# A change to a kernel

A Trainium2 kernel in raw Bass. Each change is traced through the code before it is run; then its result is given, and at the end why.

## The inputs

From the reference program:

~~~python
D_MODEL = 1024
BATCH = 1
SEQ = 256
DEPTH = 1
CHUNK = 64
ATTN_HEADS = 8
ATTN_KV_HEADS = 2
HEAD_DIM = 64
ATTN_WIDTH = ATTN_HEADS * HEAD_DIM
KV_WIDTH = ATTN_KV_HEADS * HEAD_DIM
ATTN_SCALE = HEAD_DIM ** -0.5
IDX_HEADS = 4
IDX_DIM = 64
IDX_ROPE_DIM = 32
IDX_SCALE = (IDX_HEADS ** -0.5) * (IDX_DIM ** -0.5)
IDX_TOPK_MAX = 256
QUERY_BLOCK = 128
POOL_GROUPS = 4
POOL_WINDOWS = (2, 4, 8, 16)
POOL_WIDTH = 512
POOL_GROUP_DIM = POOL_WIDTH // POOL_GROUPS
N_EXPERTS = 32
TOP_K = 4
EXPERT_DIM = D_MODEL
SWIGLU_ALPHA = 1.702
SWIGLU_LIMIT = 7.0
EXPERT_BLOCK = 256
ROPE_THETA = 10000.0
NORM_EPS = 1e-6
IN_SPLITS = (ATTN_WIDTH, KV_WIDTH, KV_WIDTH, IDX_HEADS * IDX_DIM, IDX_DIM, IDX_HEADS, POOL_WIDTH, D_MODEL, D_MODEL)
IN_WIDTH = ATTN_WIDTH + 2 * KV_WIDTH + IDX_HEADS * IDX_DIM + IDX_DIM + IDX_HEADS + POOL_WIDTH + 2 * D_MODEL
kernel_name = "hybrid_dsa_pool_moe_block"
_drawn_inputs = setup_inputs
def setup_inputs(seed: int = 0) -> dict:
    key = jax.random.key(seed)
    ks = jax.random.split(key, 24)
    L = DEPTH
    def normal(k, shape, scale):
        return jax.random.normal(k, shape, jnp.float32) * scale
    x = normal(ks[0], (BATCH, SEQ, D_MODEL), 1.0)
    offsets = jax.random.randint(ks[1], (BATCH, 1), 0, 16, dtype=jnp.int32) * CHUNK
    positions = jnp.arange(SEQ, dtype=jnp.int32)[None, :] + offsets
    return {
        "x": x,
        "positions": positions,
        "norm1_g": 1.0 + normal(ks[2], (L, D_MODEL), 0.05),
        "w_in": normal(ks[3], (L, D_MODEL, IN_WIDTH), D_MODEL ** -0.5),
        "q_norm_g": 1.0 + normal(ks[4], (L, HEAD_DIM), 0.05),
        "k_norm_g": 1.0 + normal(ks[5], (L, HEAD_DIM), 0.05),
        "idx_k_norm_g": 1.0 + normal(ks[6], (L, IDX_DIM), 0.05),
        "idx_k_norm_b": normal(ks[7], (L, IDX_DIM), 0.05),
        "w_branch_attn": normal(ks[8], (L, ATTN_WIDTH, D_MODEL), ATTN_WIDTH ** -0.5),
        "pool_mix_w": normal(ks[9], (L, POOL_GROUPS, POOL_GROUP_DIM, POOL_GROUP_DIM), POOL_GROUP_DIM ** -0.5),
        "pool_scale": 1.0 + normal(ks[10], (L, POOL_WIDTH), 0.05),
        "w_branch_pool": normal(ks[11], (L, POOL_WIDTH, D_MODEL), POOL_WIDTH ** -0.5),
        "w_out": normal(ks[12], (L, D_MODEL, D_MODEL), D_MODEL ** -0.5),
        "norm2_g": 1.0 + normal(ks[13], (L, D_MODEL), 0.05),
        "router_w": normal(ks[14], (L, D_MODEL, N_EXPERTS), D_MODEL ** -0.5),
        "router_b": normal(ks[15], (L, N_EXPERTS), 0.01),
        "w_gate_up": normal(ks[16], (L, N_EXPERTS, D_MODEL, 2 * EXPERT_DIM), D_MODEL ** -0.5),
        "b_gate_up": normal(ks[17], (L, N_EXPERTS, 2 * EXPERT_DIM), 0.02),
        "w_down": normal(ks[18], (L, N_EXPERTS, EXPERT_DIM, D_MODEL), EXPERT_DIM ** -0.5),
        "b_down": normal(ks[19], (L, N_EXPERTS, D_MODEL), 0.02),
    }
def setup_inputs(seed=0):
    import zlib
    import numpy as np
    out = dict(_drawn_inputs(seed))
    spreads = {}
    factors = {'q_norm_g': 2.762, 'b_gate_up': 5.549, 'b_down': 6.459}
    for name, (base, spread) in spreads.items():
        noise = np.random.default_rng([zlib.crc32(name.encode()), seed]).standard_normal(out[name].shape)
        drawn = base * np.exp(spread * noise) if base else spread * noise
        out[name] = __import__('jax').numpy.asarray(drawn.astype(out[name].dtype))
    for name, factor in factors.items():
        out[name] = (out[name] * factor).astype(out[name].dtype)
    return out
~~~

## The kernel

This version passes the check below. Parts that the changes do not touch are left out, as marked.

~~~python
import concourse.bass as bass
from concourse import mybir
from contextlib import ExitStack
P = 128
SEQ = 256
D = 1024
NB = SEQ // P
KC = D // P
HEADS, KV, HD = 8, 2, 64
IH, ID, IROPE = 4, 64, 32
CHUNK = 64
N_SEL = 64
GROUPS, PW = 4, 512
WINDOWS = (2, 4, 8, 16)
E, TOPK = 32, 4
T = 64
PAIRS = E // 2
BANK = 512
C_Q, C_K, C_QI, C_KI, C_POOL, C_GA, C_GP = 0, 512, 768, 1024, 1092, 1604, 2628
IN_W = 3652
EPS = 1e-6
SCALE = HD ** -0.5
IDX_SCALE = (IH ** -0.5) * (ID ** -0.5)
ALPHA, LIMIT = 1.702, 7.0
K_IDENT, K_TRI, K_ONES, K_IOTA, K_INVF = 0, 128, 256, 384, 448
K_W = 480
R_QG, R_KG, R_IG, R_IB, R_RB = 0, 64, 128, 192, 256
R_W = 288
P_G1, P_PS, P_G2 = 0, 8, 12
P_W = 20
GU_SLOTS, DN_SLOTS = 8, 2
SLOTS = GU_SLOTS + DN_SLOTS
HALVES = 12
PRE_UNITS = 24
EARLY = 5
UW = 4096
HW = 2048
NEG_MASK = -3.0e38
REPL = -3.4e38
PAD = -3.39e38
BIG_RANK = 1.0e6
TWO_PI = 6.283185307179586
MAGIC = 12582912.0
# ... lines 44 to 49 left out
def block_kernel(nc, x_d, pos_d, w_in, w_a, w_b, w_out, mix_d, router_d, w_gu, w_dn, b_dn,
                 consts_d, bands_d, rows_d, cols_d, bgu_d, out_d):
    f32, i32 = mybir.dt.float32, mybir.dt.int32
    ALU = mybir.AluOpType
    ACT = mybir.ActivationFunctionType
    AX = mybir.AxisListType.X
    ctx = ExitStack()
    with ctx:
        def sb(name, width, dt=f32, parts=P):
            return ctx.enter_context(nc.sbuf_tensor(name, [parts, width], dt))
        def sem(name):
            return ctx.enter_context(nc.semaphore(name))
        def v3(ap, a):
            return ap.rearrange("p (a n) -> p a n", a=a)
        def v4(ap, a, b):
            return ap.rearrange("p (a b n) -> p a b n", a=a, b=b)
        slot = [sb(f"slot{s}", UW) for s in range(SLOTS)]
        gu_slot = [slot[s] for s in (0, 1, 6, 7, 2, 9, 3, 8)]
        dn_slot = [slot[4], slot[5]]
        half = [slot[s // 2][:, HW * (s % 2):HW * (s % 2) + HW] for s in range(HALVES)]
        kvx_t, q_t, pool_t = slot[6][:, 0:1160], slot[6][:, 1160:2184], slot[6][:, 2184:3208]
        kidup_t, kiT_t = slot[6][:, 3208:3464], slot[6][:, 3464:3720]
        ptb, rt_t = slot[7][:, 0:3072], slot[7][:, 3072:4096]
        qT_t, attnT_t, kqT_t = (slot[8][:, 1024 * j:1024 * j + 1024] for j in range(3))
# ... lines 74 to 77 left out
        selg1 = sb("selg1", 256)
# ... lines 79 to 87 left out
        cols = sb("cols", P_W)
        bgu_t = sb("bgu", E * KC * 2)
        small = sb("small", 256)
# ... lines 91 to 96 left out
        gat_t = sb("gates", NB * E)
# ... lines 98 to 104 left out
        hT = v3(hT_t[:, :], KC)
        siga, sigp = v3(siga_t[:, :], NB), v3(sigp_t[:, :], NB)
# ... lines 107 to 111 left out
        kidup = v3(kidup_t[:, :], NB)
        score, pen = v3(rt_t[:, 0:512], NB), v3(rt_t[:, 512:1024], NB)
        attnT = v3(attnT_t, 4)
        bands = v4(bands_t, GROUPS, 3)
        mixw = v3(mixw_t[:, :], GROUPS)
        relu = v3(rel, 4)
        att = [v3(rel, HEADS), v3(xn_t[:, :], HEADS)]
        PT = [ptb[:, 0:1024].rearrange("p (k h q) -> p k h q", k=1, h=HEADS),
              ptb[:, 1024:3072].rearrange("p (k h q) -> p k h q", k=2, h=HEADS)]
        work = v3(work_t, NB)
        mixedT, pooledT = v3(kqT_t, GROUPS), v3(pooledT_t, GROUPS)
# ... lines 123 to 133 left out
        bd_sb, gatesT = dsb[0:2 * E, 512:1024], consts[0:2 * E, K_TRI:K_TRI + SEQ]
        rw = v3(selgT[:, 0:KC * E], KC)
        bank = [ctx.enter_context(nc.psum_tensor(f"bank{j}", [P, BANK], f32)) for j in range(8)]
        PAIR_BANKS = [(0, 1), (2, 3), (4, 5)]
        TB = [bank[6], bank[7]]
        SUM = [[bank[4], bank[0]], [bank[5], bank[1]]]
        GB, DB, TU, XY, SB = bank[0:2], bank[2], [bank[3], bank[6]], bank[4:6], bank[7]
        unit_in = [sem(f"unit_in{s}") for s in range(HALVES)]
        unit_used = [sem(f"unit_used{s}") for s in range(HALVES)]
        gu_in = [sem(f"gu_in{s}") for s in range(GU_SLOTS)]
        gu_used = [sem(f"gu_used{s}") for s in range(GU_SLOTS)]
        dn_in = [sem(f"dn_in{j}") for j in range(DN_SLOTS)]
        dn_used = [sem(f"dn_used{j}") for j in range(DN_SLOTS)]
        bgu_in, g2_in, turned_ready, turned_read = sem("bgu_in"), sem("g2_in"), sem("turned_ready"), sem("turned_read")
        x_in = [sem("x_in0"), sem("x_in1")]
        ident_in, cols_in, small_in, late_in = sem("ident_in"), sem("cols_in"), sem("small_in"), sem("late_in")
        rw_in, bd_in = sem("rw_in"), sem("bd_in")
        dve_step = sem("dve_step")
        xn_ready = sem("xn_ready")
        t_ready = sem("t_ready")
        t_read = [sem("t_read0"), sem("t_read1")]
        job_ready, job_read = sem("job_ready"), sem("job_read")
# ... lines 156 to 178 left out
        JOBS = ["T0", "T1", "S", "X0", "X1", "Y0", "Y1", "Y2", "Y3"]
# ... lines 180 to 191 left out
        def gu_src(e, i):
            return w_gu[bass.ds(e * D + i * 2 * P, 2 * P), :].rearrange("(p k) n -> p (k n)", k=2)
        def dn_src(e, j):
            return w_dn[bass.ds(e * D + j * 4 * P, 4 * P), :].rearrange("(p k) n -> p (k n)", k=4)
        (TJ_X, TJ_K, TJ_QI, TJ_KI, TJ_L0, TJ_L1, TJ_Q, TJ_MIX, TJ_POOL, TJ_S0, TJ_S1,
         TJ_P0, TJ_P1, TJ_O, TJ_M, TJ_H2, TJ_R, TJ_RANK) = (
            0, 4, 5, 6, 7, 9, 11, 19, 23, 13, 15, 21, 25, 29, 31, ((35, 36), (38, 40)), (37, 41), (39, 42))
        BJ_WB, BJ_WA, BJ_WO = 8, 10, 12
        def short_read(eng, n):
            eng.wait_ge(t_read[0], (n + 1) // 2)
            eng.wait_ge(t_read[1], n // 2)
        LAST_OF_BRANCH = {17: 2 * (BJ_WB + NB), 19: 2 * (BJ_WA + NB), 23: 2 * (BJ_WO + NB)}
        block = ctx.enter_context(nc.Block())
        @block.sync
        def _(sp):
            sp.dma_start(x[:, 0, :], x_d[0:P, :]).then_inc(x_in[0], 16)
            def unit_free(u):
                if u < 16 and u % 2 == 1:
                    sp.wait_ge(job_ready, u + 1)
                elif u in LAST_OF_BRANCH:
                    sp.wait_ge(job_ready, LAST_OF_BRANCH[u])
                else:
                    sp.wait_ge(unit_used[u % HALVES], u // HALVES + 1 if u % 2 == 0 else 1)
            def pre_unit(u):
                s = u % HALVES
                if u >= HALVES:
                    unit_free(u - HALVES)
                src, w = pre_unit_src(u)
                k = 4 if u < 16 else 2
                sp.dma_start(v3(half[s][:, 0:w], k), src).then_inc(unit_in[s], 16)
            def load_gu(i, e):
                sp.dma_start(gu_slot[i][:, :], gu_src(e, i % 4)).then_inc(gu_in[i], 16)
            def load_dn(j, e):
                sp.dma_start(dn_slot[j][:, :], dn_src(e, j)).then_inc(dn_in[j], 16)
            def halves_used(s):
                for u in (2 * s, 2 * s + 1):
                    unit_free(HALVES + u)
            pre_unit(0)
            sp.dma_start(x[:, 1, :], x_d[P:2 * P, :]).then_inc(x_in[1], 16)
            for u in range(1, PRE_UNITS):
                pre_unit(u)
            for j in range(DN_SLOTS):
                sp.sem_inc(dn_in[j], 16)
            for s in range(2):
                halves_used(s)
                load_gu(s, 0)
            sp.wait_ge(t_ready, TJ_O + 2)
            load_gu(2, 0)
            load_gu(3, 0)
            halves_used(2)
            load_gu(4, 1)
            sp.wait_ge(job_ready, 2 * (BJ_WB + NB))
            load_gu(5, 1)
            halves_used(3)
            load_gu(6, 1)
            sp.wait_ge(job_ready, 2 * (BJ_WA + NB))
            load_gu(7, 1)
            for j in range(DN_SLOTS):
                halves_used(4 + j)
                load_dn(j, 0)
            def gates_a(expert, used, first=0, end=4):
                for i in range(first, end):
# ... lines 254 to 303 left out
        def _(pool_e):
# ... lines 305 to 312 left out
            for k in range(2):
                for m in range(2):
                    pool_e.dma_start(g2_t[64 * m:64 * m + 64, k:KC:2],
                                     cols_d[k:P:2, P_G2 + m:P_G2 + KC:2], allow_slow_non_contiguous=True).then_inc(g2_in, 16)
            pool_e.wait_ge(t_ready, TJ_M + 4)
            for h in range(2):
                pool_e.dma_start(bd_sb[E * h:E * h + E, :], b_dn[:, 512 * h:512 * h + 512]).then_inc(bd_in, 16)
            pool_e.wait_ge(merged_ready, NB)
            pool_e.dma_start(rw, router_d.rearrange("(k p) e -> p k e", p=P)).then_inc(rw_in, 16)
        @block.scalar
        def _(act):
# ... lines 324 to 338 left out
            def job(j, dst):
                for b in range(NB):
                    act.wait_ge(job_ready, 2 * j + b + 1)
                    n = groups[j][1]
                    src = bank[PAIR_BANKS[j % 3][b]][:, 0:n]
                    nc.scalar.activation(dst[:, b, :], src, ACT.Copy, scale=small[:, 128 + b:129 + b]).then_inc(job_read, 1)
            def gate_job(j, dst, half):
                for b in range(NB):
                    act.wait_ge(job_ready, 2 * j + b + 1)
                    src = bank[PAIR_BANKS[j % 3][b]][:, :]
                    nc.scalar.activation(dst[:, b, half * 512:half * 512 + 512], src, ACT.Sigmoid,
                                         scale=small[:, 128 + b:129 + b]).then_inc(job_read, 1)
            def tcopy(j, dst, n=BANK, func=ACT.Copy):
                act.wait_ge(t_ready, j + 1)
                src = TB[j % 2][:, 0:n]
                if len(dst.shape) == 3:
                    src = v3(src, dst.shape[1])
                if len(dst.shape) == 4:
                    src = v4(src, dst.shape[1], dst.shape[2])
                nc.scalar.activation(dst, src, func).then_inc(t_read[j % 2], 1)
# ... lines 359 to 362 left out
            root(140, 16, 3)
            job(3, pool)
            tcopy(TJ_K, kT.rearrange("p k (b t) -> p b k t", b=NB))
            tcopy(TJ_QI, qiT.rearrange("p k (b t) -> p b k t", b=NB))
            tcopy(TJ_KI, kiT_t[:, :], SEQ)
            for par in range(2):
                tcopy(TJ_L0 + par, relu[:, par::2, 0:P], 2 * P, ACT.Relu)
            act.wait_ge(relu_used, 1)
            for par in range(2):
                tcopy(TJ_L1 + par, relu[:, par::2, :], BANK, ACT.Relu)
            gate_job(4, siga, 0)
            for b in range(NB):
                tcopy(TJ_Q + b, qT[:, :, b * P:b * P + P])
            gate_job(5, siga, 1)
            for b in range(NB):
                act.wait_ge(att_masked, b + 1)
                for h in range(HEADS):
# ... lines 380 to 382 left out
                if b == 0:
                    for j in range(2):
                        tcopy(TJ_MIX + j, mixedT[:, 2 * j:2 * j + 2, :])
            gate_job(6, sigp, 0)
            tcopy(TJ_P0, PT[0][:, 0, 0:4, :])
            tcopy(TJ_P1, PT[1][:, 0, 0:4, :])
            tcopy(TJ_P1 + 2, PT[1][:, 1, 0:4, :])
            gate_job(7, sigp, 1)
            for b in range(NB):
                tcopy(TJ_O + b, attnT[:, :, b * P:b * P + P])
            for j in (0, 2):
# ... lines 394 to 439 left out
                nc.scalar.activation(x[:, b, 0:512], SUM[b][0][:, :], ACT.Copy).then_inc(out_ready[0], 1)
        @block.vector
        def _(dve):
            steps = [0]
            def step(ins):
                steps[0] += 1
                ins.then_inc(dve_step, 1)
                dve.wait_ge(dve_step, steps[0])
            V = nc.vector
# ... lines 449 to 534 left out
            scaled(q4, HEADS, 140, rows[:, R_QG:R_QG + HD])
            rope(q4, [q4], HEADS, 32, 1).then_inc(roped, 1)
            dve.wait_ge(roped, 4)
            for b in range(NB):
                nk = P * (b + 1)
                short_read(dve, (TJ_L0, TJ_L1)[b] + 2)
                step(V.tensor_scalar(score[:, b, 0:nk], relu[:, 0, 0:nk], wi3[:, b, 0:1], None, ALU.mult))
# ... lines 542 to 549 left out
                top = small[:, 196:204]
                src = score[:, b, 0:nk]
                for r in range(N_SEL // 8):
                    step(V.max(out=top, in_=src))
                    step(V.match_replace(out=work[:, b, 0:nk], in_to_replace=top, in_values=src, imm_value=REPL))
                    src = work[:, b, 0:nk]
                step(V.tensor_scalar(pen[:, b, 0:nk], work[:, b, 0:nk], -3.395e38, -1.0e30, ALU.is_gt, ALU.mult))
            for b in range(NB):
                nk = P * (b + 1)
                per = BANK // nk
                first = TJ_S0 if b == 0 else TJ_S1
                if b == 1:
                    dve.wait_ge(t_ready, TJ_X + 4)
                for j in range(HEADS // per):
                    dve.wait_ge(t_ready, first + j + 1)
                    h0 = 4 * (j // 2) + j % 2 if b == 1 else j
                    V.scalar_tensor_tensor(out=att[b][:, h0:h0 + 2 * per - 1:2, :], in0=v3(TB[(first + j) % 2][:, :], per),
                                           scalar=SCALE, in1=pen[:, b, 0:nk].unsqueeze(1).to_broadcast([P, per, nk]),
                                           op0=ALU.mult, op1=ALU.add).then_inc(t_read[(first + j) % 2], 1)
                short_read(dve, first + HEADS // per)
                mx = small[:, 156 + 8 * b:164 + 8 * b]
                step(V.tensor_reduce(out=mx, in_=att[b], op=ALU.max, axis=AX))
                V.tensor_scalar(mx, mx, -1.0, None, ALU.mult).then_inc(att_masked, 1)
            for b in range(NB):
                nk = P * (b + 1)
                sums = small[:, 172 + 8 * b:180 + 8 * b]
                dve.wait_ge(att_exp, 8 * (b + 1))
                step(V.reciprocal(sums, sums))
                V.tensor_tensor(att[b], att[b], sums.unsqueeze(2).to_broadcast([P, HEADS, nk]), ALU.mult).then_inc(prob_ready, 1)
            def tcopy(j, dst):
                dve.wait_ge(t_ready, j + 1)
                V.tensor_copy(dst, v3(TB[j % 2][:, :], 4)).then_inc(t_read[j % 2], 1)
            def take_pooled(j):
                dve.wait_ge(t_ready, TJ_POOL + j + 1)
                V.tensor_tensor(pooledT[:, 2 * j:2 * j + 2, :], v3(TB[(TJ_POOL + j) % 2][:, :], 2),
                                cols[:, P_PS + 2 * j:P_PS + 2 * j + 2].unsqueeze(2).to_broadcast([P, 2, SEQ]),
                                ALU.mult).then_inc(t_read[(TJ_POOL + j) % 2], 1)
            tcopy(TJ_P0 + 1, PT[0][:, 0, 4:8, :])
            for j in range(2):
                take_pooled(j)
            tcopy(TJ_P1 + 1, PT[1][:, 0, 4:8, :])
            tcopy(TJ_P1 + 3, PT[1][:, 1, 4:8, :])
            dve.wait_ge(job_read, 16)
            def gated(j0, b, gate):
                j = j0 + b
                for h in range(2):
                    dve.wait_ge(job_ready, 2 * j + 1 + h)
                    V.tensor_tensor(gate[:, b, 512 * h:512 * h + 512], bank[PAIR_BANKS[j % 3][h]][:, :],
                                    gate[:, b, 512 * h:512 * h + 512], ALU.mult).then_inc(job_read, 1)
            for b in range(NB):
                gated(BJ_WB, b, sigp)
# ... lines 601 to 614 left out
            def residual(b, h):
                j = BJ_WO + b
                dve.wait_ge(job_ready, 2 * j + 1 + h)
                V.tensor_tensor(x[:, b, 512 * h:512 * h + 512], bank[PAIR_BANKS[j % 3][h]][:, :],
                                x[:, b, 512 * h:512 * h + 512], ALU.add).then_inc(job_read, 1)
                dve.wait_ge(job_read, 2 * j + 1 + h)
                dve.sem_inc(x2_ready, 1)
# ... lines 622 to 762 left out
        def _(pe):
            MM = nc.tensor.matmul
# ... lines 765 to 778 left out
                    ins = nc.tensor.transpose(dst[:, k * P:k * P + P], s, ident)
                ins.then_inc(t_ready, 1)
            def unit(u):
                s = u % HALVES
                pe.wait_ge(unit_in[s], 16 * (u // HALVES + 1))
                return half[s]
            def free_unit(u, ins):
                ins.then_inc(unit_used[u % HALVES], 1)
            def free_banks(j):
                if j >= 3:
                    pe.wait_ge(job_read, 2 * (j - 2))
            def projection(j, between=None, under={}):
                free_banks(j)
                n = groups[j][1]
                for half in range(2):
                    u = 2 * j + half
                    w = v3(unit(u)[:, 0:4 * n], 4)
                    for b in range(NB):
                        for k in range(4):
                            kc = 4 * half + k
                            for call in under.get(8 * half + 4 * b + k, ()):
                                call()
                            ins = MM(bank[PAIR_BANKS[j % 3][b]][:, 0:n], hT[:, kc, b * P:b * P + P], w[:, k, :],
                                     start=kc == 0, stop=kc == KC - 1)
                            if between is not None and (half, b, k) == (0, 0, 1):
                                between()
                        if between is not None and (half, b) == (0, 0):
                            short_read(pe, TJ_X + 4)
                        if half == 0 and b == 1:
                            free_unit(u, ins)
                        if half == 1:
                            ins.then_inc(job_ready, 1)
            def branch(b, j0, u0, nk, lhs, between=()):
                j = j0 + b
                free_banks(j)
                for k in range(nk):
                    for at, call in between:
                        if k == at:
                            call()
                    u = u0 + k // 2
                    w = v3(unit(u)[:, :], 2)
                    for h in range(2):
                        ins = MM(bank[PAIR_BANKS[j % 3][h]][:, :], lhs[:, k, b * P:b * P + P], w[:, k % 2, 512 * h:512 * h + 512],
                                 start=k == 0, stop=k == nk - 1)
                        if k == nk - 1:
                            ins.then_inc(job_ready, 1)
                    if b == NB - 1 and k % 2 == 1 and k < nk - 1:
                        free_unit(u, ins)
            pe.wait_ge(ident_in, 16)
            def turn_x(b):
                pe.wait_ge(x_in[b], 16)
                for g in range(2):
# ... lines 831 to 852 left out
            def index_scores(b):
                short_read(pe, TJ_KI + 1)
                nk = P * (b + 1)
                j = (TJ_L0, TJ_L1)[b]
                dst = [t_job(j + par) for par in range(2)]
                for i in range(2):
                    for par in range(2):
                        r = 64 * par
                        ins = MM(dst[par][:, i * nk:i * nk + nk], qiT[r:r + 64, i, b * P:b * P + P], kiT_t[r:r + 64, 0:nk],
                                 start=True, stop=True)
                        if i == 1:
                            ins.then_inc(t_ready, 1)
            def turn_q(b):
                pe.wait_ge(roped, 4)
                transposes(TJ_Q + b, [qq[:, b, P * g:P * g + P] for g in range(4)])
            def scores(b, pair):
                short_read(pe, TJ_Q + 2)
                nk = P * (b + 1)
                per = BANK // nk
                j = (TJ_S0, TJ_S1)[b] + 2 * pair
                dst = [t_job(j + par) for par in range(2)]
                for i in range(per):
                    for par in range(2):
                        h = 4 * pair + par + 2 * i
                        r = 64 * par
                        ins = MM(dst[par][:, i * nk:i * nk + nk], qT[r:r + 64, h // 2, b * P:b * P + P], kT[r:r + 64, h // 4, 0:nk],
                                 start=True, stop=True)
                        if i == per - 1:
                            ins.then_inc(t_ready, 1)
            def turn_probs(b, kb, g):
                pe.wait_ge(prob_ready, b + 1)
                transposes((TJ_P0, TJ_P1)[b] + 2 * kb + g,
                           [att[b][:, 4 * g + i, kb * P:kb * P + P] for i in range(4)])
            def mix(j):
                pe.wait_ge(late_in, 32)
                pe.wait_ge(job_read, 8)
                dst = t_job(TJ_MIX + j)
                for i in range(2):
                    g = 2 * j + i
                    MM(dst[:, i * SEQ:i * SEQ + P], pool[:, 0, g * P:g * P + P], bands[:, g, 0, :], start=True, stop=True)
                    MM(dst[:, i * SEQ + P:(i + 1) * SEQ], pool[:, 0, g * P:g * P + P], bands[:, g, 1, :], start=True, stop=False)
                    ins = MM(dst[:, i * SEQ + P:(i + 1) * SEQ], pool[:, 1, g * P:g * P + P], bands[:, g, 2, :], start=False, stop=True)
                ins.then_inc(t_ready, 1)
            def pooled(j):
                short_read(pe, TJ_MIX + 2)
                dst = t_job(TJ_POOL + j)
                for i in range(2):
                    g = 2 * j + i
                    ins = MM(dst[:, i * SEQ:(i + 1) * SEQ], mixw[:, g, :], mixedT[:, g, :], start=True, stop=True)
                ins.then_inc(t_ready, 1)
            def attended(b):
                short_read(pe, TJ_P1 + 4)
                dst = t_job(TJ_O + b)
                for kv in range(KV):
                    for par in range(2):
                        for kb in range(b + 1):
                            h0 = 4 * kv + par
                            ins = MM(dst[64 * par:64 * par + 64, kv * 2 * P:(kv + 1) * 2 * P],
                                     kvqi[:, kb, P + 64 * kv:P + 64 * kv + 64], PT[b][:, kb, h0:h0 + 3:2, :],
                                     start=kb == 0, stop=kb == b)
                ins.then_inc(t_ready, 1)
            projection(4, under={2: [turn_k], 4: [turn_qi], 6: [turn_ki], 9: [lambda: index_scores(0)],
                                 12: [lambda: index_scores(1)]})
            projection(5, under={4: [lambda: turn_q(0)], 6: [lambda: turn_q(1)], 13: [lambda: scores(0, 0)]})
            projection(6, under={1: [lambda: scores(1, 0)], 4: [lambda: scores(1, 1)], 6: [lambda: mix(0)],
                                 8: [lambda: mix(1)]})
            projection(7, under={1: [lambda: turn_probs(0, 0, 0)], 3: [lambda: turn_probs(0, 0, 1)],
                                 5: [lambda: pooled(0)], 7: [lambda: pooled(1)],
                                 9: [lambda: turn_probs(1, 0, 0)], 11: [lambda: turn_probs(1, 0, 1)],
                                 13: [lambda: turn_probs(1, 1, 0)], 15: [lambda: turn_probs(1, 1, 1)]})
            short_read(pe, TJ_POOL + 2)
            branch(0, BJ_WB, 16, 4, pooledT, ((2, lambda: attended(0)), (3, lambda: attended(1))))
            branch(1, BJ_WB, 16, 4, pooledT)
            short_read(pe, TJ_O + 2)
            branch(0, BJ_WA, 18, 4, attnT)
            def turn_merged(b):
# ... lines 929 to 977 left out
            for h in range(2):
                for k in range(KC):
# ... lines 980 to 985 left out
                    if h == 1 and k == 6:
                        ranks(0)
                    u = 20 + k // 2
                    ins = MM(bank[PAIR_BANKS[(BJ_WO + 1) % 3][h]][:, :], hT[:, k, P:2 * P],
                             v3(unit(u)[:, :], 2)[:, k % 2, 512 * h:512 * h + 512], start=k == 0, stop=k == KC - 1)
                    if k == KC - 1:
                        ins.then_inc(job_ready, 1)
# ... lines 993 to 1168 left out
def kernel(**inputs):
# ... lines 1170 to 1176 left out
    cols = np.concatenate([a["norm1_g"].reshape(KC, P).T, a["pool_scale"].reshape(GROUPS, P).T,
                           a["norm2_g"].reshape(KC, P).T], axis=1)
# ... lines 1179 to 1189 left out
    args = [nc.dram_tensor(k, v.shape, mb.dt.from_np(v.dtype), kind="ExternalInput").ap() for k, v in arrays.items()]
    out = nc.dram_tensor("out_dram", (SEQ, D), mb.dt.float32, kind="ExternalOutput").ap()
# ... lines 1192 to 1195 left out
~~~

## The check

Each version is built for the chip and then run in the instruction-level simulator with its race detector on. The run must end, and the outputs must be finite and agree with the reference within bounds. A version can fail by a data race, a semaphore race, a deadlock, NaN or inf, wrong values, a read of memory that it has not written, or a refusal by the build. The simulator fills memory that was never written with NaN and refuses most reads of bytes that still belong to an earlier tile.

## Change 1, to the kernel above

~~~diff
--- before.py
+++ after.py
@@ -64,8 +64,8 @@
         def v4(ap, a, b):
             return ap.rearrange("p (a b n) -> p a b n", a=a, b=b)
         slot = [sb(f"slot{s}", UW) for s in range(SLOTS)]
-        gu_slot = [slot[s] for s in (0, 1, 6, 7, 2, 9, 3, 8)]
-        dn_slot = [slot[4], slot[5]]
+        gu_slot = [slot[s] for s in (0, 1, 6, 7, 3, 9, 4, 8)]
+        dn_slot = [slot[5], slot[2]]
         half = [slot[s // 2][:, HW * (s % 2):HW * (s % 2) + HW] for s in range(HALVES)]
         kvx_t, q_t, pool_t = slot[6][:, 0:1160], slot[6][:, 1160:2184], slot[6][:, 2184:3208]
         kidup_t, kiT_t = slot[6][:, 3208:3464], slot[6][:, 3464:3720]
@@ -112,6 +112,10 @@
         kidup = v3(kidup_t[:, :], NB)
         score, pen = v3(rt_t[:, 0:512], NB), v3(rt_t[:, 512:1024], NB)
         attnT = v3(attnT_t, 4)
+        s1, s2, s3, s4 = (v3(t, 4) for t in (ptb[:, 0:512], ptb[:, 512:1024], attnT_t[:, 0:512], attnT_t[:, 512:1024]))
+        a11, a12, a21, a22 = hT[:, 0:4, 0:P], hT[:, 4:8, 0:P], hT[:, 0:4, P:2 * P], hT[:, 4:8, P:2 * P]
+        gate_w = [[half[8], half[10], half[9], half[11]], [half[0], half[2], half[1], half[3]]]
+        t1_t, t2_t = half[4], half[5]
         bands = v4(bands_t, GROUPS, 3)
         mixw = v3(mixw_t[:, :], GROUPS)
         relu = v3(rel, 4)
@@ -134,18 +138,23 @@
         bd_sb, gatesT = dsb[0:2 * E, 512:1024], consts[0:2 * E, K_TRI:K_TRI + SEQ]
         rw = v3(selgT[:, 0:KC * E], KC)
         bank = [ctx.enter_context(nc.psum_tensor(f"bank{j}", [P, BANK], f32)) for j in range(8)]
-        PAIR_BANKS = [(0, 1), (2, 3), (4, 5)]
+        PAIR = [(0, 1), (2, 3), (4, 5), (0, 1), (4, 5), (0, 1), (2, 3), (4, 5), (0, 1), (2, 3)]
+        GATE_BANKS = [[bank[j] for j in (2, 3, 4, 5)], [bank[j] for j in (0, 1, 2, 3)]]
         TB = [bank[6], bank[7]]
         SUM = [[bank[4], bank[0]], [bank[5], bank[1]]]
         GB, DB, TU, XY, SB = bank[0:2], bank[2], [bank[3], bank[6]], bank[4:6], bank[7]
         unit_in = [sem(f"unit_in{s}") for s in range(HALVES)]
         unit_used = [sem(f"unit_used{s}") for s in range(HALVES)]
+        sums_ready, part_ready = sem("sums_ready"), [sem("part_ready0"), sem("part_ready1")]
+        prod_done, prod_read = sem("prod_done"), sem("prod_read")
+        p1_copied, gate_done = sem("p1_copied"), sem("gate_done")
         gu_in = [sem(f"gu_in{s}") for s in range(GU_SLOTS)]
         gu_used = [sem(f"gu_used{s}") for s in range(GU_SLOTS)]
         dn_in = [sem(f"dn_in{j}") for j in range(DN_SLOTS)]
         dn_used = [sem(f"dn_used{j}") for j in range(DN_SLOTS)]
         bgu_in, g2_in, turned_ready, turned_read = sem("bgu_in"), sem("g2_in"), sem("turned_ready"), sem("turned_read")
         x_in = [sem("x_in0"), sem("x_in1")]
+        filled = sem("filled")
         ident_in, cols_in, small_in, late_in = sem("ident_in"), sem("cols_in"), sem("small_in"), sem("late_in")
         rw_in, bd_in = sem("rw_in"), sem("bd_in")
         dve_step = sem("dve_step")
@@ -195,27 +204,36 @@
             return w_dn[bass.ds(e * D + j * 4 * P, 4 * P), :].rearrange("(p k) n -> p (k n)", k=4)
         (TJ_X, TJ_K, TJ_QI, TJ_KI, TJ_L0, TJ_L1, TJ_Q, TJ_MIX, TJ_POOL, TJ_S0, TJ_S1,
          TJ_P0, TJ_P1, TJ_O, TJ_M, TJ_H2, TJ_R, TJ_RANK) = (
-            0, 4, 5, 6, 7, 9, 11, 19, 23, 13, 15, 21, 25, 29, 31, ((35, 36), (38, 40)), (37, 41), (39, 42))
-        BJ_WB, BJ_WA, BJ_WO = 8, 10, 12
+            0, 4, 5, 6, 7, 9, 11, 19, 21, 13, 15, 23, 25, 29, 31, ((35, 36), (38, 40)), (37, 41), (39, 42))
+        BJ_WB, BJ_WA, BJ_WO = 4, 6, 8
         def short_read(eng, n):
             eng.wait_ge(t_read[0], (n + 1) // 2)
             eng.wait_ge(t_read[1], n // 2)
+        def half_of(u):
+            return u if u < HALVES else (0, 1, 2, 3, 6, 7, 8, 9, 10, 11, 4, 5)[u - HALVES]
+        N_PROD, N_SUM = 7, 7
         LAST_OF_BRANCH = {17: 2 * (BJ_WB + NB), 19: 2 * (BJ_WA + NB), 23: 2 * (BJ_WO + NB)}
         block = ctx.enter_context(nc.Block())
         @block.sync
         def _(sp):
             sp.dma_start(x[:, 0, :], x_d[0:P, :]).then_inc(x_in[0], 16)
             def unit_free(u):
-                if u < 16 and u % 2 == 1:
+                if u < 8 and u % 2 == 1:
                     sp.wait_ge(job_ready, u + 1)
+                elif u < 8:
+                    sp.wait_ge(unit_used[u], 1)
+                elif u < 16:
+                    sp.wait_ge(prod_done, N_PROD * (u // 4 - 1))
                 elif u in LAST_OF_BRANCH:
                     sp.wait_ge(job_ready, LAST_OF_BRANCH[u])
                 else:
-                    sp.wait_ge(unit_used[u % HALVES], u // HALVES + 1 if u % 2 == 0 else 1)
+                    sp.wait_ge(unit_used[half_of(u)], 2 if u in (16, 22) else 1)
             def pre_unit(u):
-                s = u % HALVES
-                if u >= HALVES:
-                    unit_free(u - HALVES)
+                s = half_of(u)
+                if u >= 22:
+                    sp.wait_ge(prod_done, N_PROD + 3)
+                elif u >= HALVES:
+                    unit_free(s)
                 src, w = pre_unit_src(u)
                 k = 4 if u < 16 else 2
                 sp.dma_start(v3(half[s][:, 0:w], k), src).then_inc(unit_in[s], 16)
@@ -223,9 +241,9 @@
                 sp.dma_start(gu_slot[i][:, :], gu_src(e, i % 4)).then_inc(gu_in[i], 16)
             def load_dn(j, e):
                 sp.dma_start(dn_slot[j][:, :], dn_src(e, j)).then_inc(dn_in[j], 16)
-            def halves_used(s):
-                for u in (2 * s, 2 * s + 1):
-                    unit_free(HALVES + u)
+            def units_used(u):
+                for i in range(2):
+                    unit_free(u + i)
             pre_unit(0)
             sp.dma_start(x[:, 1, :], x_d[P:2 * P, :]).then_inc(x_in[1], 16)
             for u in range(1, PRE_UNITS):
@@ -233,21 +251,21 @@
             for j in range(DN_SLOTS):
                 sp.sem_inc(dn_in[j], 16)
             for s in range(2):
-                halves_used(s)
+                units_used(12 + 2 * s)
                 load_gu(s, 0)
             sp.wait_ge(t_ready, TJ_O + 2)
             load_gu(2, 0)
             load_gu(3, 0)
-            halves_used(2)
+            units_used(16)
             load_gu(4, 1)
             sp.wait_ge(job_ready, 2 * (BJ_WB + NB))
             load_gu(5, 1)
-            halves_used(3)
+            units_used(18)
             load_gu(6, 1)
             sp.wait_ge(job_ready, 2 * (BJ_WA + NB))
             load_gu(7, 1)
             for j in range(DN_SLOTS):
-                halves_used(4 + j)
+                units_used(20 + 2 * j)
                 load_dn(j, 0)
             def gates_a(expert, used, first=0, end=4):
                 for i in range(first, end):
@@ -314,6 +332,24 @@
                 for m in range(2):
                     pool_e.dma_start(g2_t[64 * m:64 * m + 64, k:KC:2],
                                      cols_d[k:P:2, P_G2 + m:P_G2 + KC:2], allow_slow_non_contiguous=True).then_inc(g2_in, 16)
+            w11, w12, w21, w22 = gate_w[1]
+            parts = [0]
+            def part(out, a, b):
+                for c in range(0, HW, 512):
+                    parts[0] += 1
+                    nc.gpsimd.tensor_tensor(out[:, c:c + 512], a[:, c:c + 512], b[:, c:c + 512], ALU.subtract).then_inc(part_ready[1], 1)
+                pool_e.wait_ge(part_ready[1], parts[0])
+            pool_e.wait_ge(prod_done, 3)
+            pool_e.wait_ge(part_ready[0], 4)
+            pool_e.wait_ge(unit_in[0], 32)
+            pool_e.wait_ge(unit_in[2], 32)
+            part(t1_t, w12, w11)
+            pool_e.wait_ge(unit_in[3], 32)
+            part(t2_t, w22, t1_t)
+            part(w12, w22, w12)
+            pool_e.wait_ge(unit_in[1], 32)
+            pool_e.wait_ge(prod_done, N_PROD + 1)
+            part(w11, w21, t2_t)
             pool_e.wait_ge(t_ready, TJ_M + 4)
             for h in range(2):
                 pool_e.dma_start(bd_sb[E * h:E * h + E, :], b_dn[:, 512 * h:512 * h + 512]).then_inc(bd_in, 16)
@@ -340,14 +376,15 @@
                 for b in range(NB):
                     act.wait_ge(job_ready, 2 * j + b + 1)
                     n = groups[j][1]
-                    src = bank[PAIR_BANKS[j % 3][b]][:, 0:n]
+                    src = bank[PAIR[j][b]][:, 0:n]
                     nc.scalar.activation(dst[:, b, :], src, ACT.Copy, scale=small[:, 128 + b:129 + b]).then_inc(job_read, 1)
-            def gate_job(j, dst, half):
-                for b in range(NB):
-                    act.wait_ge(job_ready, 2 * j + b + 1)
-                    src = bank[PAIR_BANKS[j % 3][b]][:, :]
-                    nc.scalar.activation(dst[:, b, half * 512:half * 512 + 512], src, ACT.Sigmoid,
-                                         scale=small[:, 128 + b:129 + b]).then_inc(job_read, 1)
+            def copy_p1(g, gate):
+                act.wait_ge(prod_done, N_PROD * g + 1)
+                nc.scalar.activation(gate[:, 0, 0:512], GATE_BANKS[g][0][:, :], ACT.Copy).then_inc(p1_copied, 1)
+            def gate_rest(g, gate, b, half, count):
+                act.wait_ge(prod_read, N_SUM * g + count)
+                t = gate[:, b, 512 * half:512 * half + 512]
+                nc.scalar.activation(t, t, ACT.Sigmoid, scale=small[:, 128 + b:129 + b]).then_inc(gate_done, 1)
             def tcopy(j, dst, n=BANK, func=ACT.Copy):
                 act.wait_ge(t_ready, j + 1)
                 src = TB[j % 2][:, 0:n]
@@ -363,6 +400,7 @@
             root(140, 16, 3)
             job(3, pool)
             tcopy(TJ_K, kT.rearrange("p k (b t) -> p b k t", b=NB))
+            copy_p1(0, siga)
             tcopy(TJ_QI, qiT.rearrange("p k (b t) -> p b k t", b=NB))
             tcopy(TJ_KI, kiT_t[:, :], SEQ)
             for par in range(2):
@@ -370,10 +408,13 @@
             act.wait_ge(relu_used, 1)
             for par in range(2):
                 tcopy(TJ_L1 + par, relu[:, par::2, :], BANK, ACT.Relu)
-            gate_job(4, siga, 0)
             for b in range(NB):
                 tcopy(TJ_Q + b, qT[:, :, b * P:b * P + P])
-            gate_job(5, siga, 1)
+            gate_rest(0, siga, 0, 0, 4)
+            gate_rest(0, siga, 0, 1, 5)
+            gate_rest(0, siga, 1, 1, 6)
+            gate_rest(0, siga, 1, 0, 7)
+            copy_p1(1, sigp)
             for b in range(NB):
                 act.wait_ge(att_masked, b + 1)
                 for h in range(HEADS):
@@ -383,11 +424,13 @@
                 if b == 0:
                     for j in range(2):
                         tcopy(TJ_MIX + j, mixedT[:, 2 * j:2 * j + 2, :])
-            gate_job(6, sigp, 0)
+            gate_rest(1, sigp, 0, 0, 4)
             tcopy(TJ_P0, PT[0][:, 0, 0:4, :])
+            gate_rest(1, sigp, 0, 1, 5)
+            gate_rest(1, sigp, 1, 1, 6)
             tcopy(TJ_P1, PT[1][:, 0, 0:4, :])
+            gate_rest(1, sigp, 1, 0, 7)
             tcopy(TJ_P1 + 2, PT[1][:, 1, 0:4, :])
-            gate_job(7, sigp, 1)
             for b in range(NB):
                 tcopy(TJ_O + b, attnT[:, :, b * P:b * P + P])
             for j in (0, 2):
@@ -440,6 +483,7 @@
                 nc.scalar.activation(x[:, b, 0:512], SUM[b][0][:, :], ACT.Copy).then_inc(out_ready[0], 1)
         @block.vector
         def _(dve):
+            nc.vector.memset(selg1[:, :], 0.0).then_inc(filled, 1)
             steps = [0]
             def step(ins):
                 steps[0] += 1
@@ -535,6 +579,38 @@
             scaled(q4, HEADS, 140, rows[:, R_QG:R_QG + HD])
             rope(q4, [q4], HEADS, 32, 1).then_inc(roped, 1)
             dve.wait_ge(roped, 4)
+            V.tensor_tensor(s1, a21, a22, ALU.add).then_inc(sums_ready, 1)
+            V.tensor_tensor(s3, a11, a21, ALU.subtract).then_inc(sums_ready, 1)
+            dve.wait_ge(sums_ready, 2)
+            V.tensor_tensor(s2, s1, a11, ALU.subtract).then_inc(sums_ready, 1)
+            dve.wait_ge(sums_ready, 3)
+            V.tensor_tensor(s4, a12, s2, ALU.subtract).then_inc(sums_ready, 1)
+            w11, w12, w21, w22 = gate_w[0]
+            dve.wait_ge(job_ready, 6)
+            dve.wait_ge(unit_in[8], 16)
+            dve.wait_ge(unit_in[10], 16)
+            V.tensor_tensor(t1_t, w12, w11, ALU.subtract).then_inc(part_ready[0], 1)
+            dve.wait_ge(unit_in[11], 16)
+            dve.wait_ge(part_ready[0], 1)
+            V.tensor_tensor(t2_t, w22, t1_t, ALU.subtract).then_inc(part_ready[0], 1)
+            V.tensor_tensor(w12, w22, w12, ALU.subtract).then_inc(part_ready[0], 1)
+            dve.wait_ge(unit_in[9], 16)
+            dve.wait_ge(prod_done, 1)
+            dve.wait_ge(part_ready[0], 3)
+            V.tensor_tensor(w11, w21, t2_t, ALU.subtract).then_inc(part_ready[0], 1)
+            def gate_sum(g, *which):
+                b0, b1, b2, b3 = (t[:, :] for t in GATE_BANKS[g])
+                gate = (siga, sigp)[g]
+                c11, c12, c21, c22 = gate[:, 0, 0:512], gate[:, 0, 512:1024], gate[:, 1, 0:512], gate[:, 1, 512:1024]
+                for i in which:
+                    product, out, a, b = [(2, c21, b1, c11), (3, c22, b2, c21), (4, c21, b3, c21), (5, c11, b0, c11),
+                                          (6, c12, b1, c22), (6, c22, b3, c22), (7, c21, b2, c21)][i]
+                    dve.wait_ge(prod_done, N_PROD * g + product)
+                    if i == 0:
+                        dve.wait_ge(p1_copied, g + 1)
+                    else:
+                        dve.wait_ge(prod_read, N_SUM * g + i)
+                    V.tensor_tensor(out, a, b, ALU.add).then_inc(prod_read, 1)
             for b in range(NB):
                 nk = P * (b + 1)
                 short_read(dve, (TJ_L0, TJ_L1)[b] + 2)
@@ -550,10 +626,16 @@
                 top = small[:, 196:204]
                 src = score[:, b, 0:nk]
                 for r in range(N_SEL // 8):
+                    if (b, r) == (1, 4):
+                        gate_sum(0, 2)
                     step(V.max(out=top, in_=src))
                     step(V.match_replace(out=work[:, b, 0:nk], in_to_replace=top, in_values=src, imm_value=REPL))
                     src = work[:, b, 0:nk]
                 step(V.tensor_scalar(pen[:, b, 0:nk], work[:, b, 0:nk], -3.395e38, -1.0e30, ALU.is_gt, ALU.mult))
+                if b == 0:
+                    gate_sum(0, 0, 1)
+                else:
+                    gate_sum(0, 3, 4, 5, 6)
             for b in range(NB):
                 nk = P * (b + 1)
                 per = BANK // nk
@@ -566,35 +648,42 @@
                     V.scalar_tensor_tensor(out=att[b][:, h0:h0 + 2 * per - 1:2, :], in0=v3(TB[(first + j) % 2][:, :], per),
                                            scalar=SCALE, in1=pen[:, b, 0:nk].unsqueeze(1).to_broadcast([P, per, nk]),
                                            op0=ALU.mult, op1=ALU.add).then_inc(t_read[(first + j) % 2], 1)
+                    if (b, j) == (1, 1):
+                        gate_sum(1, 0)
                 short_read(dve, first + HEADS // per)
                 mx = small[:, 156 + 8 * b:164 + 8 * b]
                 step(V.tensor_reduce(out=mx, in_=att[b], op=ALU.max, axis=AX))
                 V.tensor_scalar(mx, mx, -1.0, None, ALU.mult).then_inc(att_masked, 1)
+            def take_pooled(j):
+                dve.wait_ge(t_ready, TJ_POOL + j + 1)
+                V.tensor_tensor(pooledT[:, 2 * j:2 * j + 2, :], v3(TB[(TJ_POOL + j) % 2][:, :], 2),
+                                cols[:, P_PS + 2 * j:P_PS + 2 * j + 2].unsqueeze(2).to_broadcast([P, 2, SEQ]),
+                                ALU.mult).then_inc(t_read[(TJ_POOL + j) % 2], 1)
+            gate_sum(1, 1)
             for b in range(NB):
                 nk = P * (b + 1)
                 sums = small[:, 172 + 8 * b:180 + 8 * b]
                 dve.wait_ge(att_exp, 8 * (b + 1))
                 step(V.reciprocal(sums, sums))
                 V.tensor_tensor(att[b], att[b], sums.unsqueeze(2).to_broadcast([P, HEADS, nk]), ALU.mult).then_inc(prob_ready, 1)
+                if b == 0:
+                    gate_sum(1, 2)
+                    for j in range(2):
+                        take_pooled(j)
             def tcopy(j, dst):
                 dve.wait_ge(t_ready, j + 1)
                 V.tensor_copy(dst, v3(TB[j % 2][:, :], 4)).then_inc(t_read[j % 2], 1)
-            def take_pooled(j):
-                dve.wait_ge(t_ready, TJ_POOL + j + 1)
-                V.tensor_tensor(pooledT[:, 2 * j:2 * j + 2, :], v3(TB[(TJ_POOL + j) % 2][:, :], 2),
-                                cols[:, P_PS + 2 * j:P_PS + 2 * j + 2].unsqueeze(2).to_broadcast([P, 2, SEQ]),
-                                ALU.mult).then_inc(t_read[(TJ_POOL + j) % 2], 1)
+            gate_sum(1, 3, 4, 5)
             tcopy(TJ_P0 + 1, PT[0][:, 0, 4:8, :])
-            for j in range(2):
-                take_pooled(j)
+            gate_sum(1, 6)
             tcopy(TJ_P1 + 1, PT[1][:, 0, 4:8, :])
             tcopy(TJ_P1 + 3, PT[1][:, 1, 4:8, :])
-            dve.wait_ge(job_read, 16)
+            dve.wait_ge(gate_done, 8)
             def gated(j0, b, gate):
                 j = j0 + b
                 for h in range(2):
                     dve.wait_ge(job_ready, 2 * j + 1 + h)
-                    V.tensor_tensor(gate[:, b, 512 * h:512 * h + 512], bank[PAIR_BANKS[j % 3][h]][:, :],
+                    V.tensor_tensor(gate[:, b, 512 * h:512 * h + 512], bank[PAIR[j][h]][:, :],
                                     gate[:, b, 512 * h:512 * h + 512], ALU.mult).then_inc(job_read, 1)
             for b in range(NB):
                 gated(BJ_WB, b, sigp)
@@ -615,7 +704,7 @@
             def residual(b, h):
                 j = BJ_WO + b
                 dve.wait_ge(job_ready, 2 * j + 1 + h)
-                V.tensor_tensor(x[:, b, 512 * h:512 * h + 512], bank[PAIR_BANKS[j % 3][h]][:, :],
+                V.tensor_tensor(x[:, b, 512 * h:512 * h + 512], bank[PAIR[j][h]][:, :],
                                 x[:, b, 512 * h:512 * h + 512], ALU.add).then_inc(job_read, 1)
                 dve.wait_ge(job_read, 2 * j + 1 + h)
                 dve.sem_inc(x2_ready, 1)
@@ -779,13 +868,19 @@
                     ins = nc.tensor.transpose(dst[:, k * P:k * P + P], s, ident)
                 ins.then_inc(t_ready, 1)
             def unit(u):
-                s = u % HALVES
+                s = half_of(u)
                 pe.wait_ge(unit_in[s], 16 * (u // HALVES + 1))
                 return half[s]
             def free_unit(u, ins):
-                ins.then_inc(unit_used[u % HALVES], 1)
+                ins.then_inc(unit_used[half_of(u)], 1)
             def free_banks(j):
-                if j >= 3:
+                if j == BJ_WB:
+                    pe.wait_ge(prod_read, N_SUM)
+                elif j == BJ_WB + 1:
+                    pe.wait_ge(prod_read, N_SUM + 5)
+                elif j == BJ_WA:
+                    pe.wait_ge(prod_read, 2 * N_SUM)
+                elif j >= 3:
                     pe.wait_ge(job_read, 2 * (j - 2))
             def projection(j, between=None, under={}):
                 free_banks(j)
@@ -798,7 +893,7 @@
                             kc = 4 * half + k
                             for call in under.get(8 * half + 4 * b + k, ()):
                                 call()
-                            ins = MM(bank[PAIR_BANKS[j % 3][b]][:, 0:n], hT[:, kc, b * P:b * P + P], w[:, k, :],
+                            ins = MM(bank[PAIR[j][b]][:, 0:n], hT[:, kc, b * P:b * P + P], w[:, k, :],
                                      start=kc == 0, stop=kc == KC - 1)
                             if between is not None and (half, b, k) == (0, 0, 1):
                                 between()
@@ -818,12 +913,15 @@
                     u = u0 + k // 2
                     w = v3(unit(u)[:, :], 2)
                     for h in range(2):
-                        ins = MM(bank[PAIR_BANKS[j % 3][h]][:, :], lhs[:, k, b * P:b * P + P], w[:, k % 2, 512 * h:512 * h + 512],
+                        ins = MM(bank[PAIR[j][h]][:, :], lhs[:, k, b * P:b * P + P], w[:, k % 2, 512 * h:512 * h + 512],
                                  start=k == 0, stop=k == nk - 1)
                         if k == nk - 1:
                             ins.then_inc(job_ready, 1)
                     if b == NB - 1 and k % 2 == 1 and k < nk - 1:
                         free_unit(u, ins)
+            pe.wait_ge(filled, 1)
+            for _ in range(5):
+                MM(bank[5][:, 0:256], selg1[:, 0:P], selg1[:, :], start=True, stop=True)
             pe.wait_ge(ident_in, 16)
             def turn_x(b):
                 pe.wait_ge(x_in[b], 16)
@@ -911,18 +1009,54 @@
                                      kvqi[:, kb, P + 64 * kv:P + 64 * kv + 64], PT[b][:, kb, h0:h0 + 3:2, :],
                                      start=kb == 0, stop=kb == b)
                 ins.then_inc(t_ready, 1)
-            projection(4, under={2: [turn_k], 4: [turn_qi], 6: [turn_ki], 9: [lambda: index_scores(0)],
-                                 12: [lambda: index_scores(1)]})
-            projection(5, under={4: [lambda: turn_q(0)], 6: [lambda: turn_q(1)], 13: [lambda: scores(0, 0)]})
-            projection(6, under={1: [lambda: scores(1, 0)], 4: [lambda: scores(1, 1)], 6: [lambda: mix(0)],
-                                 8: [lambda: mix(1)]})
-            projection(7, under={1: [lambda: turn_probs(0, 0, 0)], 3: [lambda: turn_probs(0, 0, 1)],
-                                 5: [lambda: pooled(0)], 7: [lambda: pooled(1)],
-                                 9: [lambda: turn_probs(1, 0, 0)], 11: [lambda: turn_probs(1, 0, 1)],
-                                 13: [lambda: turn_probs(1, 1, 0)], 15: [lambda: turn_probs(1, 1, 1)]})
+            def gates(g, under):
+                b0, b1, b2, b3 = GATE_BANKS[g]
+                w11, w12, w21, w22 = (v3(w, 4) for w in gate_w[g])
+                t1, t2 = v3(t1_t, 4), v3(t2_t, 4)
+                t3, t4 = w12, w11
+                n = (1, 4)[g]
+                def product(i, acc, lhs, rhs):
+                    for k in range(4):
+                        for call in under.get(4 * i + k, ()):
+                            call()
+                        ins = MM(acc[:, :], lhs[:, k, :], rhs[:, k, :], start=k == 0, stop=k == 3)
+                    ins.then_inc(prod_done, 1)
+                unit(8 + 4 * g)
+                if g == 0:
+                    pe.wait_ge(job_read, 4)
+                else:
+                    pe.wait_ge(job_read, 8)
+                product(0, b0, a11, w11)
+                pe.wait_ge(sums_ready, 4)
+                pe.wait_ge(part_ready[g], 2 * n)
+                product(1, b1, s2, t2)
+                if g == 0:
+                    pe.wait_ge(job_read, 6)
+                else:
+                    pe.wait_ge(prod_read, 4)
+                product(2, b2, s1, t1)
+                pe.wait_ge(part_ready[g], 3 * n)
+                if g == 1:
+                    pe.wait_ge(prod_read, 5)
+                product(3, b3, s3, t3)
+                unit(9 + 4 * g)
+                pe.wait_ge(p1_copied, g + 1)
+                product(4, b0, a12, w21)
+                unit(11 + 4 * g)
+                pe.wait_ge(prod_read, N_SUM * g + 1)
+                product(5, b1, s4, w22)
+                pe.wait_ge(part_ready[g], 4 * n)
+                pe.wait_ge(prod_read, N_SUM * g + 2)
+                product(6, b2, a22, t4)
+            gates(0, {2: [turn_k], 4: [turn_qi], 6: [turn_ki], 9: [lambda: index_scores(0)], 12: [lambda: index_scores(1)],
+                      18: [lambda: turn_q(0)], 20: [lambda: turn_q(1)]})
+            gates(1, {3: [lambda: scores(0, 0)], 7: [lambda: scores(1, 0)], 10: [lambda: scores(1, 1)],
+                      12: [lambda: mix(0)], 14: [lambda: mix(1)], 16: [lambda: pooled(0)], 18: [lambda: pooled(1)],
+                      22: [lambda: turn_probs(0, 0, 0)], 24: [lambda: turn_probs(0, 0, 1)], 26: [lambda: turn_probs(1, 0, 0)]})
             short_read(pe, TJ_POOL + 2)
-            branch(0, BJ_WB, 16, 4, pooledT, ((2, lambda: attended(0)), (3, lambda: attended(1))))
-            branch(1, BJ_WB, 16, 4, pooledT)
+            branch(0, BJ_WB, 16, 4, pooledT, ((1, lambda: turn_probs(1, 0, 1)), (2, lambda: turn_probs(1, 1, 0)),
+                                              (3, lambda: turn_probs(1, 1, 1))))
+            branch(1, BJ_WB, 16, 4, pooledT, ((1, lambda: attended(0)), (2, lambda: attended(1))))
             short_read(pe, TJ_O + 2)
             branch(0, BJ_WA, 18, 4, attnT)
             def turn_merged(b):
@@ -986,7 +1120,7 @@
                     if h == 1 and k == 6:
                         ranks(0)
                     u = 20 + k // 2
-                    ins = MM(bank[PAIR_BANKS[(BJ_WO + 1) % 3][h]][:, :], hT[:, k, P:2 * P],
+                    ins = MM(bank[PAIR[BJ_WO + 1][h]][:, :], hT[:, k, P:2 * P],
                              v3(unit(u)[:, :], 2)[:, k % 2, 512 * h:512 * h + 512], start=k == 0, stop=k == KC - 1)
                     if k == KC - 1:
                         ins.then_inc(job_ready, 1)
~~~

### Trace

1. The hunks in order.
- `gu_slot`/`dn_slot` are permuted: slots 3 and 4 become gu slots 4 and 6, slots 5 and 2 become dn slots.
- New views: `s1`, `s2` in `ptb`; `s3`, `s4` in `attnT_t`; `a11`..`a22` in `hT`; `gate_w` over halves 8–11 and 0–3; `t1_t`, `t2_t` = `half[4]`, `half[5]`.
- `PAIR`, `GATE_BANKS` replace `PAIR_BANKS`; new semaphores include `part_ready`, `prod_done`, `prod_read`, `filled`.
- TJ_POOL, TJ_P0 and BJ_* are renumbered; `half_of`, `unit_free`, `pre_unit`, `units_used` change.
- Pool gains four `part` calls on t1, t2, w12, w11.
- ACT: `copy_p1`, `gate_rest` replace `gate_job`.
- DVE: a `selg1` memset, sums, parts, `gate_sum`; `take_pooled` moves.
- PE: five warm-up matmuls into bank 5, `gates`, new `free_banks`, moved transposes.

2. Does the algebra give the gates? With t4 = w21 − t2, the products are P1=a11·w11, s2·t2, s1·t1, s3·t3, a12·w21, s4·w22, a22·t4. `gate_sum` forms c21=P1+s2t2; c22=that+s1t1; c21 adds s3t3; c11=P1+a12w21; c12=c22+s4w22; c22 adds s3t3; c21 adds a22t4. This is the seven-product 2×2 scheme with the sign of t4 folded in. Units 8, 10, 9, 11 are w11, w12, w21, w22 by row half and column half, matching the views. The sigmoids take c11, c12, c22, c21 at counts 4, 5, 6, 7, each after its last write.

3. Are the PSUM banks free? Group 0 uses banks 2, 3, 4, 5: `job_read` 4 covers job 1, and 6 covers job 2. Rewriting b0 waits `p1_copied`; b1 waits `prod_read` 1; b2 waits 2. Group 1 uses banks 0–3: `job_read` 8 covers job 3; bank 2 waits `prod_read` 4, when group 0's b0 sum is done; bank 3 waits 5, when its b1 sum is done. In group 1 the b1 and b2 rewrites wait 8 and 9. Jobs 4, 5, 6 wait 7, 12, 14, covering banks 4/5, 0/1 and 2/3. Job 7 waits `job_read` 10, which is job 4's pair. No conflict appears. Each DVE sum has one PSUM input, as the Trainium skill's PSUM page requires.

4. Do `s1`..`s4` survive? `PT[0]` overlaps s1 and s2, and is first written after `turn_probs(0,0,0)` at index 22, past products 1 and 2 of group 1. The TensorE page says matmuls complete in program order, so `t_ready` covers those reads. `attnT` is written after `attended`, past product 5. Earlier users of these views in left-out lines cannot be traced here. `hT` is complete before DVE reads it, because job 0's projection needed `short_read(pe, TJ_X + 4)`, and q came from job 2, which follows it on PE.

5. Do the waits deadlock? Group 0: `copy_p1` needs product 0, whose only inner call is `turn_k`, and ACT has `tcopy(TJ_K)` ahead of it. DVE's part 4 needs product 0 only. DVE sums 0 and 1 need products 1 and 2, and PE product 5 needs sum 0. Group 1: `gate_sum(1,0)` sits after the reads of `scores(1,0)`, before `scores(1,1)` reads. `pooled` at 16 needs ACT's MIX copies, which need only block 0's exponentials. `turn_probs(1,0,0)` at 26 needs job 23 read by ACT, behind `prod_read` 11; DVE reaches that from product 4. The chain advances.

6. Are the weight halves reloaded safely? Units 12–15 wait for the projections on halves 0–3. Units 18–21 wait `prod_done` 7, the whole of group 0, whose product 6 waits for DVE's four parts. `load_gu(0)` and `load_gu(1)` wait 14, the whole of group 1, whose product 6 waits `part_ready[1]` 16. So those halves are closed by the PE's last product.

7. Who uses `t1_t` and `t2_t`? DVE's first write waits `job_ready` 6, the end of job 2 on halves 4 and 5. Pool's rewrite waits `prod_done` 3 and `part_ready[0]` 4: PE has read t1 and t2, and DVE's part 4 has read t2. Group 0 to group 1 is closed on both readers.

8. What follows group 1? `half_of(22)` = 4 and `half_of(23)` = 5, loaded by SP under `sp.wait_ge(prod_done, N_PROD + 3)`, that is 10. Value 10 means products 0, 1 and 2 of group 1. Product 1 reads t2 and waits `part_ready[1]` 2·4 = 8; product 2 reads t1 and waits `prod_read` 4 besides. Half 4: PE's read is done, and Pool's read of t1 in `part(t2_t, w22, t1_t)` is among the 8 increments. Half 4 is closed.

9. Half 5: Pool also runs `part(w11, w21, t2_t)`, with b = `t2_t`, four chunks of 512 giving `part_ready[1]` 13 to 16. It starts after part 3 (value 12), `unit_in[1]` 32 and `prod_done` 8. Does 10 imply 16? Outside Pool, part 4's count is waited on only by product 6, `pe.wait_ge(part_ready[g], 4 * n)`, so among the product counts the read is ordered only before `prod_done` 14. Product 3 waits 12, and it too comes after 10. Thus SP can pass at 10 with Pool at count 8, and parts 3 and 4 still to run.

10. Does another SP wait ahead of unit 23 cover it? Units 16 and 17 wait `unit_used[6]` and `job_ready` 8; 18–21 wait `prod_done` 7; 22 waits 10. None names `part_ready[1]`, and the waits of 14 come after the loop. Unit 23's destination is the output-projection half that `unit(23)` later reads whole, so it overlaps t2. Pool's own later waits do not hold back SP. Nothing orders the DMA's write of `half[5]` after Pool's four reads; the overlap is also likely in time, since eight Pool chunks remain after count 8 while PE needs two products to reach 10.

11. Remaining places. The warm-up reads `selg1` after `filled`, and bank 5 is restarted by job 2; later `selg1` writers are in left-out lines. Slot unions match the new gu/dn order: slot 3 holds units 16/17, slot 4 18/19, slot 5 20/21, slot 2 22/23. `unit_used` expects 2 for units 16 and 22, 1 for 18 and 20, consistent with `gates` freeing nothing.

12. The sums, banks and slots hold. The fault met first is the unordered pair of step 9: unit 23's DMA into `half[5]` against Pool's read of `t2_t`. It is unordered on every schedule, so a data race is the likely report; damaged t4 values would be only its consequence.

Verdict before the run: it fails with a data race (chance of passing: 6 in 100).

### Result

The version failed with a data race.

~~~text
RaceCondition: Single-core race (core 0)
WRITE(slot2) without proper synchronization with prior op READ(slot2) which is Pool instruction #28, but this WRITE is only synchronized with Pool instructions through #23. The current op is SDMA packets on HWDGE queue of SP (qSPDynamicHW) engines 0,1,2,3,4,5,6,7,8,9,10,11,12,13,14,15 (#25 on engine 0).
Prior Instruction I-396 :  PL TensorTensor wait:S[prod_done]>=8 out=[dt.float32@slot0_set:[[4096, 128], [1, 512]]] in=[dt.float32@slot0_set+2048:[[4096, 128], [1, 512]], dt.float32@slot2_set+2048:[[4096, 128], [1, 512]]] op=AluOpType.subtract  update:S[part_ready1]++1
Current Instruction I-89 :  SP DMACopy wait:S[prod_done]>=10 out=[dt.float32@slot2_set+2048:[[4096, 128], [1024, 2], [1, 1024]]] in=[dt.float32@w_out_dram_set+786432:[[1024, 128], [131072, 2], [1, 1024]]] queue=qSPDynamicHW mode=Copy oob_is_err=True cce_op=AluOpType.bypass single_packet=False ant_dge_precooked=True  update:S[unit_in5]+=16
~~~

## Trying a fix

Step 9 found this fault. I-89, at `prod_done` 10, is unit 23 into `half[5]`; I-396, Pool #28 at `prod_done` 8, is the first chunk of `part(w11, w21, t2_t)`. Ordering through Pool #23 stops short; unit 23 needs `part_ready[1]` 16, while unit 22 is already closed.

~~~diff
--- before.py
+++ after.py
@@ -233,4 +233,6 @@
                 if u >= 22:
                     sp.wait_ge(prod_done, N_PROD + 3)
+                    if u == 23:
+                        sp.wait_ge(part_ready[1], 16)
                 elif u >= HALVES:
                     unit_free(s)
~~~

Four `part` calls of four chunks make 16, so the last count closes every Pool read of `t2_t`; PE's read is closed at `prod_done` 10. Part 4 needs only `unit_in[1]` 32 and `prod_done` 8, and unit 13 is issued earlier by SP, so no cycle of waits appears. The remaining risk is a later fault in left-out lines, such as another user of the views or of `selg1`; it seems smaller than the chance of passing. Chance of passing: 82 in 100.

The patched version passed the check.

The pass confirms that the added order closes the reported pair and that no other fault stops the simulator's check; the patched version was not run on a chip. The patch cures the fault and gives up only unit 23's overlap with Pool's parts 3 and 4. A wait for `prod_done` 14 there would also cover it, later. "Part 4 needs only" is false: in Pool's order part 4 also follows the first three `part` calls and their waits, `part_ready[1]` 12 among them. Units 12, 14 and 15, which those calls need, are issued before unit 23 too, so the conclusion about the cycle stands.

## Why change 1 failed

A wait covers only the work ordered before the increments that it counts; the rule follows from the code's semaphores. Before the change, `half[5]` had the PE as its one reader among the printed lines, and its reload waited for `job_ready` 6, the end of the matmuls on it. The change made DVE and Pool readers of it as well. DVE's read is closed by group 0's product 6, which waits for `part_ready[0]` 4; Pool's reads are covered by a product count only as far as the PE had waited for Pool in that product or an earlier one.

A chip could return wrong values. The Trainium skill's architecture page says that engines run in parallel and synchronise only through semaphores, so the load could replace `t2_t` before Pool forms t4 and corrupt the gate. That outcome is not run.

The trace in hindsight. The forecast was right, and by the reported cause. Step 9 decided it and step 10 closed the way out through an earlier SP wait; both hold. Step 8's clearing of `half[4]` stands: the patched version adds a wait for `u == 23` alone. Its pass also settles, for the simulator, the doubts that steps 4 and 11 left on unprinted lines about earlier users of the sum views and later `selg1` writers. Step 5 leans partly on the left-out `t_job`, and step 4's statement that q came from job 2 rests on lines left out. Step 5's claim that the MIX copies "need only block 0's exponentials" is false: they also need the `mix` results, and in ACT's order they follow group 0's four `gate_rest` calls and `copy_p1(1, sigp)`.

To carry over. When a reloaded buffer gains a reader on another engine, list every reader through its last use and check that the reload's waits together imply each one; here a product count covered the PE's read of `t2_t` but not Pool's later one.
